# A change to a kernel

A Trainium2 kernel in raw Bass. Each change is traced through the code before it is run; then its result is given, and at the end why.

## The inputs

From the reference program:

~~~python
D_MODEL = 1024
BATCH = 1
SEQ = 256
DEPTH = 1
D_RNN = D_MODEL
RNN_BLOCKS = 16
RNN_BLOCK_W = D_RNN // RNN_BLOCKS
CONV_W = 4
LRU_C = 8.0
HEAD_DIM = 64
N_Q_HEADS = D_MODEL // HEAD_DIM
N_KV_HEADS = 4
GQA_GROUP = N_Q_HEADS // N_KV_HEADS
WINDOW = 128
ATTN_BLOCK = WINDOW
ROPE_THETA = 10000.0
Q_W = N_Q_HEADS * HEAD_DIM
KV_W = N_KV_HEADS * HEAD_DIM
D_FF = 4 * D_MODEL
PLE_DIM = 256
NORM_EPS = 1e-6
IN_WIDTHS = [D_RNN, D_RNN, Q_W, KV_W, KV_W, D_MODEL, D_MODEL]
IN_TOTAL = int(sum(IN_WIDTHS))
SPLIT_IDX = [int(v) for v in np.cumsum(IN_WIDTHS)[:-1]]
CHUNK = 64
Q_BLOCK = 128
MLA_HEADS = 8
Q_LORA = 384
KV_LORA = 256
NOPE_DIM = 64
ROPE_DIM = 32
V_DIM = 64
POOL_WIDTH = 512
POOL_WINDOWS = (2, 4, 8, 16)
N_POOL_GROUPS = len(POOL_WINDOWS)
POOL_GROUP_DIM = POOL_WIDTH // N_POOL_GROUPS
MEM_LEN = 256
MEM_HEADS = 4
MEM_HEAD_DIM = D_MODEL // MEM_HEADS
N_GROUPS = 4
EXPERTS_PER_GROUP = 8
N_EXPERTS = N_GROUPS * EXPERTS_PER_GROUP
EXPERT_FF = 256
TOP_K = 2
def setup_inputs(seed=0):
    out = dict(first_inputs(seed))
    for name, value in second_inputs(seed + 1).items():
        if name != "x":
            out[name + "_2"] = value
    return out
def setup_inputs(seed=0):
    import zlib
    import numpy as np
    out = dict(_drawn_inputs(seed))
    spreads = {}
    factors = {'g_mix': 4.034,
     'conv_b': 2.882,
     'b_rg': 8.0,
     'b_ig': 8.0,
     'q_gain': 5.504,
     'k_gain': 8.0,
     'sinks': 4.079,
     'g_ple': 8.0,
     'mix_norm_g_2': 6.359,
     'q_norm_g_2': 8.0,
     'kv_norm_g_2': 8.0,
     'xattn_norm_g_2': 8.0,
     'mem_norm_g_2': 8.0,
     'ffn_norm_g_2': 2.837,
     'b_router_group_2': 34.766,
     'b_router_expert_2': 12.628,
     'final_norm_g_2': 7.957}
    for name, (base, spread) in spreads.items():
        noise = np.random.default_rng([zlib.crc32(name.encode()), seed]).standard_normal(out[name].shape)
        drawn = base * np.exp(spread * noise) if base else spread * noise
        out[name] = __import__('jax').numpy.asarray(drawn.astype(out[name].dtype))
    for name, factor in factors.items():
        out[name] = (out[name] * factor).astype(out[name].dtype)
    return out
~~~

## The kernel

This version passes the check below. Parts that the changes do not touch are left out, as marked.

~~~python
from contextlib import ExitStack
import numpy as np
import concourse.bass as bass
from concourse import mybir
ALU = mybir.AluOpType
ACT = mybir.ActivationFunctionType
AXX = mybir.AxisListType.X
F = mybir.dt.float32
R = mybir.dt.float32r
I32 = mybir.dt.int32
S = 256
D = 1024
# ... lines 13 to 68 left out
    def mat(name, lead, k, cols, key=None):
        nk = k // 128
        for b, (c0, w) in enumerate(cols):
# ... lines 72 to 116 left out
TURNS = [("x", 8), ("mem", 8), ("m", 8), ("mlp", 8), ("p", 2), ("ple", 8), ("mix2", 8), ("q", 3), ("k", 2), ("m2", 8), ("xa", 8),
         ("ffn", 8)]
SQUARES = [("x", 2), ("mem", 2), ("w_out", 4), ("mlp", 4), ("ple", 4), ("q", 2), ("k", 2), ("w_mix_out_2", 4), ("w_xo_2", 4)]
# ... lines 120 to 137 left out
def build(nc, A, out):
    with ExitStack() as ctx:
        S = {k: ctx.enter_context(nc.semaphore(f"s_{k}")) for k in SEMAPHORES}
        PE, ACTE, DVE, POOL, SP = nc.tensor, nc.scalar, nc.vector, nc.gpsimd, nc.sync
# ... lines 142 to 159 left out
        BT = sb("BT", 2304)
        RA = sb("RA", 2080)
        RB = sb("RB", 2048)
        RC = sb("RC", 2048)
        RDK = sb("RDK", 2048)
        RD, KT = RDK[:, 0:1024], RDK[:, 1024:2048]
        TH, TL = [sbe("th0", 2048, R), 0], [sbe("tl0", 2048, R), 0]
        WH = [sbe(f"wh{i}", SLOT, R) for i in range(NW)]
        WL = [sbe(f"wl{i}", SLOT, R) for i in range(NW)]
        TH[1], TL[1] = sbe("th1", 2048, R), sbe("tl1", 2048, R)
# ... lines 170 to 172 left out
        PB = [ctx.enter_context(nc.psum_tensor(f"pb{i}", [128, 512], F)) for i in range(8)]
        def v3(t, a, n, off=0):
            return t[:, off:off + a * n].rearrange("p (a n) -> p a n", a=a)
        def cst(name, n=None, off=0):
            o = CAT[name] + off
            return CT[:, o:o + n]
# ... lines 179 to 190 left out
        U = {key: i for i, (key, _) in enumerate(units)}
# ... lines 192 to 214 left out
        def evicted(key, n=2):
# ... lines 216 to 219 left out
        TB_, SQ = starts(TURNS), starts(SQUARES)
# ... lines 221 to 236 left out
        W = [{"mx": small(8), "nm": small(8), "dn": small(8), "sk": small(8)} for i in range(2)]
# ... lines 238 to 277 left out
        def chunk(t, c, n=1):
            return t[:, 256 * c:256 * (c + n)]
# ... lines 280 to 283 left out
        SSV = {n: (S0[:, 0:1536], RC[:, 0:1536])[n % 2] for n in range(4)}
        SSV[4], SSV[5] = S0[:, 0:1536], BT[:, 512:2048]
        AREA = {n: [S0[:, 1536:1920], RC[:, 1536:1920], BT[:, 0:384], BT[:, 384:768]] if n < 4 else
                [KT[:, 0:384], KT[:, 384:768], S0[:, 1536:1920], BT[:, 0:384]] for n in range(6)}
        DST = {n: 0 if n < 4 else 4 for n in range(6)}
        def heads_of(n):
            return [4 * (n % 4) + i for i in range(4)]
        def att_lhs(n, h, t):
            if n >= 4:
                return S1[0:96, 256 * h + 128 * t:256 * h + 128 * t + 128]
            r, c = slice(64 * (h % 2), 64 * (h % 2) + 64), (h // 2) * 256 + t * 128
            return S1[r, c:c + 128]
        def att_rhs(n, h, a, b):
            if n >= 4:
                return RC[0:96, 256 * h + a:256 * h + b]
            r, c = slice(64 * (h % 2), 64 * (h % 2) + 64), (h // 4) * 256
            return KT[r, c + a:c + b]
        def att_val(n, h, t):
            return VM[:, t, h, :] if n >= 4 else KV[:, t, 256 + 64 * (h // 4):256 + 64 * (h // 4) + 64]
# ... lines 303 to 312 left out
        def load(i):
# ... lines 314 to 322 left out
            elif m >= 0 and slot(i) in ("ga", "gb", "bt"):
                SP.wait_ge(S["turn_mm"], TB_["m2"] + 8)
# ... lines 325 to 367 left out
        def sp_main():
            SP.dma_start(v3(X, 2, D), A["x"][0].rearrange("(t p) d -> p t d", p=128)).then_inc(S["d_x"], 16)
# ... lines 370 to 414 left out
        def pe_tokens(key, r, nu, which, k0, w, ready=None, at=(), first=None):
            banks = banks_of(key)
# ... lines 417 to 433 left out
        def pe_features(key, r, nu, which, ready=None, at=()):
            banks = banks_of(key)
# ... lines 436 to 474 left out
        def pe_turn(name, src, chunks, banks=(0, 1, 2, 3), step=1, ready=None, free=None):
            for c in chunks:
                b = banks[c % len(banks)]
                if ready is not None and c % 4 == 0:
                    PE.wait_ge(*ready(c))
                if c >= len(banks):
                    PE.wait_ge(S["turn_lo"], TB_[name] + c - len(banks) + 1)
                elif free is not None:
                    for f in free(b):
                        PE.wait_ge(*f)
                for t in range(2):
                    x = src[:, t, 128 * c:128 * c + 128] if step == 1 else src[:, t, c:128 * step:step]
                    m = PE.transpose(PB[b][:, 128 * t:128 * t + 128], x, ident)
                m.then_inc(S["turn_mm"], 1)
        def pe_row(rs, b):
            for t in range(2):
                m = PE.matmul(PB[b][:, 128 * t:128 * t + 128], rs[:, t:t + 1].to_broadcast([128, 128]), ident, start=True, stop=True,
                              skip_group_check=True)
            m.then_inc(S["row_mm"], 1)
        def pe_rnn_gates(c):
# ... lines 495 to 500 left out
            for j in range(2):
                m = PE.matmul(PB[b][:, 256 * j:256 * j + 256], BLOCKS[:, j, c, :], xc, start=True, stop=True, skip_group_check=True)
# ... lines 503 to 511 left out
        def pe_turn_q(j):
            b = 2 + j % 2
            PE.wait_ge(S["kq_T"], j + 1)
            for c in range(2):
                for t in range(2):
# ... lines 517 to 530 stand in the diff
                          skip_group_check=True).then_inc(S["sc_mm"], 1)
        def pe_turn_probs(n, two, scored=0):
            SS = SSV[n].rearrange("p (h n) -> p h n", h=4)
            if two == 0:
                PE.wait_ge(S["prob"], 2 * n + 2)
# ... lines 536 to 542 stand in the diff
                    PE.wait_ge(S["pt"], 4 * n + i - 1)
                for j in range(3):
# ... lines 545 to 564 stand in the diff
                hi, lo, _ = pe_weights(i)
                if r == 0:
                    PE.wait_ge(S["hid_lo"], 2 * b + 2)
                if b == 0 and r == 0:
                    PE.wait_ge(S["turn_lo"], TB_["mlp"] + 8)
                for h in range(2):
                    for t in range(2):
                        for k in range(2):
                            kk = 4 * (b % 2) + 2 * r + k
                            c = slice(kk * 256 + t * 128, kk * 256 + t * 128 + 128)
                            m = pe_mm3(PB[2 * t + h][:, :], TH[1][:, c], TL[1][:, c], hi[:, k, 512 * h:512 * h + 512],
# ... lines 576 to 579 left out
        def pe_pool():
# ... lines 581 to 583 left out
            for g in range(4):
                PE.matmul(PB[2 + g // 2][:, 256 * (g % 2):256 * (g % 2) + 256], PW[:, g, :], UP[:, g, 16:272], start=(g % 2 == 0), stop=True,
                          skip_group_check=True).then_inc(S["pool_mm"], 1)
        def pe_turn2(q, src):
            if q == 0:
                PE.wait_ge(S["qrope2"], 2)
                PE.wait_ge(S["row"], 2)
                PE.wait_ge(S["turn_lo"], TB_["k"] + 2)
# ... lines 592 to 602 left out
        def pe_m_scores(h):
# ... lines 604 to 607 left out
            elif h == 0:
                PE.wait_ge(S["turn_lo"], TB_["xa"] + 8)
# ... lines 610 to 636 left out
        def pe_main():
# ... lines 638 to 654 left out
            for b in range(2):
# ... lines 656 to 660 left out
                if b == 0:
                    PE.wait_ge(S["d_rows"], 224)
                    PE.wait_ge(S["turn_lo"], TB_["x"] + 8)
# ... lines 664 to 677 left out
                        pe_rnn_gates(6 + r)
            for b in range(4):
                for r in range(2):
                    pe_tokens(("gates", b), r, 2, 0, 0, 512, None, {4: pe_turn_k} if (b, r) == (0, 1) else ())
# ... lines 682 to 703 stand in the diff
            for b in range(2):
                for r in range(2):
                    pe_tokens(("w_rnn_proj", b), r, 2, 1, 0, 512, (lambda kk: (S["y_lo"], kk // 2 + 1)) if b == 0 else None,
                              at_proj[b, r])
            for b in range(4):
                for r in range(2):
                    if b < 2:
                        pe_features(("w_xkv_2", b), r, 2, 0, turned("mem") if b == 0 else None, at_xkv[b, r])
                    else:
                        pe_tokens(("w_xkv_2", b), r, 2, 0, 0, 512, None, at_xkv[b, r])
            def turn_m(chunks):
                pe_turn("m", v3(GA, 2, 1024), chunks, ready=lambda c: (S["merged"], 2 if c < 4 else 4),
                        free=lambda b: [(S["pt"], 16), (S["o_lo"], 8)])
            def turn_x(name, before, chunks, free=None, **how):
                pe_turn(name, v3(X, 2, D), chunks, ready=lambda c: evicted((before, c // 4)), free=free, **how)
            for b in range(2):
                for r in range(2):
                    pe_tokens(("w_attn_proj", b), r, 2, 1, 0, 512, (lambda kk: (S["o_lo"], kk + 1)) if b == 0 else None,
                              {2: lambda: pe_values(3)} if (b, r) == (0, 0) else ())
                    if (b, r) == (1, 0):
                        turn_m(range(4))
            for b in range(2):
                for r in range(2):
                    pe_tokens(("w_out", b), r, 2, 0, 0, 512, turned("m") if b == 0 else None,
                              {4: lambda: turn_m(range(4, 8))} if (b, r) == (0, 0) else ())
                    if (b, r) == (1, 0):
                        turn_x("mlp", "w_out", range(4), free=lambda b: [(S["turn_lo"], TB_["m"] + 5 + b)])
# ... lines 731 to 741 left out
            def turn_ple(chunks):
                pe_turn("ple", v3(X, 2, D), chunks, banks=(0, 2, 1, 3), ready=lambda c: (S["mlp_x"], 2 if c < 4 else 4),
                        free=lambda b: [(S["mlp_x"], 2 if b % 2 == 0 else 4)])
# ... lines 745 to 747 left out
            def turn_mix2(chunks):
                pe_turn("mix2", v3(X, 2, D), chunks, ready=lambda c: (S["ple_x"], 2 if c < 4 else 4),
                        free=lambda b: [(S["turn_lo"], TB_["ple"] + 8)])
# ... lines 751 to 760 left out
            def row_mix2():
                PE.wait_ge(*scaled("mix2"))
                PE.wait_ge(S["turn_lo"], TB_["mix2"] + 8)
                pe_row(rs_of["mix2"], 0)
            def turn_q(c):
                if c == 0:
                    PE.wait_ge(*evicted(("lat", 0)))
                    PE.wait_ge(S["turn_lo"], TB_["mix2"] + 8)
                pe_turn("q", QL, (c,), banks=(2, 3))
            def turn_k(c):
                if c == 0:
                    PE.wait_ge(*evicted(("lat", 1)))
                pe_turn("k", kvn_src, (c,), banks=(2, 3), free=lambda b: [(S["turn_lo"], TB_["q"] + 3)])
            pe_features(("lat", 2), 0, 2, 0, None, {1: lambda: turn_q(0), 2: lambda: turn_q(1), 4: lambda: turn_q(2), 5: row_mix2})
            pe_features(("lat", 2), 1, 2, 0, None, {1: lambda: turn_k(0), 2: lambda: turn_k(1)})
            for b in range(2):
                pe_tokens(("w_q_up_2", b), 0, 1, 1, 0, 384, (lambda kk: (S["turn_lo"], TB_["q"] + kk + 1)) if b == 0 else None)
            for b in range(2):
# ... lines 779 to 790 stand in the diff
                        (3, 1): {1: lambda: pe_turn_probs(5, 1), 5: lambda: pe_values(5)}}
            for b in range(4):
                for r in range(2):
# ... lines 794 to 796 left out
            def turn_m2(chunks):
                pe_turn("m2", v3(GB, 2, 1024), chunks, ready=lambda c: (S["merged"], 6 if c < 4 else 8),
                        free=lambda b: [(S["pt"], 24), (S["o_lo"], 12)])
            pe_tokens(("w_attn_branch_2", 0), 0, 1, 1, 4, 512, lambda kk: (S["o_lo"], 8 + kk - 3))
            pe_tokens(("w_attn_branch_2", 1), 0, 1, 1, 4, 512, None, {5: lambda: turn_m2(range(4))})
            for b in range(2):
                for r in range(2):
                    pe_tokens(("w_mix_out_2", b), r, 2, 1, 0, 512, turned("m2") if b == 0 else None,
                              {4: lambda: turn_m2(range(4, 8))} if (b, r) == (0, 0) else ())
                    if (b, r) == (1, 0):
                        turn_x("xa", "w_mix_out_2", range(4), free=lambda b: [(S["turn_lo"], TB_["m2"] + 5 + b)])
# ... lines 808 to 856 left out
            PE.matmul(PB[1][:, 32:96].rearrange("p (a n) -> p a n", a=2), UO[:, 128:256], both_tiles, start=False, stop=False,
                      skip_group_check=True)
            PE.matmul(PB[1][:, 64:96], UO[:, 128:256], MK[:, 32:64], start=False, stop=True, skip_group_check=True).then_inc(S["rank_mm"], 1)
# ... lines 860 to 871 left out
        def act_turn(name, chunks, gain, which, scale=1.0, c0=0, banks=(0, 1, 2, 3), free=None):
            for c in chunks:
                b = banks[c % len(banks)]
                ACTE.wait_ge(S["turn_mm"], TB_[name] + c + 1)
# ... lines 876 to 892 left out
        def act_copy_pair(key, dst, func=ACT.Copy, scale=1.0):
# ... lines 894 to 905 left out
        def act_rnn_gates(c):
# ... lines 907 to 919 left out
            for dst, k in ((S1, sp4n), (S0, sp8n)):
                ACTE.activation(chunk(dst, c), T1, ACT.Exp, bias=k[:, c:c + 1], scale=k[:, c:c + 1]).then_inc(S["gate_a"], 1)
# ... lines 922 to 927 left out
        def act_gelu_square(j):
# ... lines 929 to 936 left out
            ACTE.activation(GT_[j % 2], chunk(RB, 2 * j, 2), ACT.Square, scale=float(np.sqrt(0.044715))).then_inc(S["gelu_sq"], 1)
# ... lines 938 to 940 left out
        def act_rnn_out(j):
            ACTE.wait_ge(S["rnn_y"], j + 1)
            ACTE.activation(chunk(TH[1], 2 * j, 2), chunk(RB, 2 * j, 2), ACT.Copy).then_inc(S["y_hi"], 1)
        def act_turn_k():
            for j in range(2):
# ... lines 946 to 948 left out
                ACTE.activation(KT[:, 512 * j:512 * j + 512], PB[2 + j][:, :], ACT.Copy).then_inc(S["kq_T"], 1)
        def act_turn_q():
            ACTE.wait_ge(S["scan"], 8)
            for j in range(4):
                ACTE.wait_ge(S["kq_mm"], j + 3)
                ACTE.activation(S1[:, 512 * j:512 * j + 512], PB[2 + j % 2][:, :], ACT.Copy).then_inc(S["kq_T"], 1)
        def act_exps(n, *two):
            SS, w = SSV[n].rearrange("p (h n) -> p h n", h=4), W[n % 2]
            ACTE.wait_ge(S["negmax"], n + 1)
            for i in [i for x in two for i in (2 * x, 2 * x + 1)]:
                h = heads_of(n)[i]
                for t in range(2):
                    sl = SS[:, i, 0:128] if t == 0 else SS[:, i, 128:384]
# ... lines 962 to 966 left out
            ACTE.activation(W[n % 2]["sk"], W[n % 2]["sk"], ACT.Exp).then_inc(S["sk_exp"], 1)
        def act_probs(n, two):
            for i in (2 * two, 2 * two + 1):
# ... lines 970 to 981 stand in the diff
            if h >= 2:
                ACTE.wait_ge(S["xt_mm"], h - 1)
            for t in range(2):
# ... lines 985 to 991 left out
        def act_m_values(h):
# ... lines 993 to 995 left out
            ACTE.activation(TH[1][:, 512 * h:512 * h + 512], PB[3][:, :], ACT.Copy).then_inc(S["xo_hi"], 1)
        def act_main():
# ... lines 998 to 1010 left out
            for c in (0, 2, 4, 6):
                ACTE.wait_ge(S["turn_mm"], c + 1)
                ACTE.activation(chunk(S1, c), PB[c % 4][:, 0:256], ACT.Copy, scale=col("g_mix", c)).then_inc(S["xt_a"], 1)
            for c in (4, 6, 0, 2):
                ACTE.wait_ge(S["xt_a"], c // 2 + 1)
                ACTE.wait_ge(S["xt_d"], c // 2 + 1)
                ACTE.activation(chunk(TH[0], c, 2), chunk(S1, c, 2), ACT.Copy).then_inc(S["turn_hi"], 2)
# ... lines 1018 to 1023 left out
            for b in range(2):
                for r in range(2):
                    act_unit("x", b, r)
                    if (b, r) == (0, 0):
                        ACTE.wait_ge(S["used"], 1)
                        ACTE.wait_ge(S["turn_lo"], TB_["x"] + 8)
                        ACTE.dma_start(v3(S1, 2, D), A["mem_2"][0].rearrange("(t p) d -> p t d", p=128)).then_inc(S["d_mem"], 16)
# ... lines 1031 to 1097 left out
            ACTE.dma_start(v3(RB, 2, D), A["mem_2"][0].rearrange("(t p) d -> p t d", p=128)).then_inc(S["d_mem"], 16)
# ... lines 1099 to 1102 left out
            for t in range(2):
                ACTE.activation(v3(RB, 2, D)[:, t, :], v3(RB, 2, D)[:, t, :], ACT.Copy, scale=mrs[:, t:t + 1]).then_inc(S["mem_scaled"], 1)
            act_turn("mem", range(4), "mem_norm_g_2", 0, banks=(2, 3), free=[(S["used"], U["gates", 3, 1] + 1)])
            act_unit("w_rnn_proj", 1, 0)
            act_turn("mem", range(4, 8), "mem_norm_g_2", 0, banks=(2, 3))
# ... lines 1108 to 1113 left out
                if b < 2:
                    act_copy_pair(("w_xkv_2", b), lambda h: RA[:, (4 * b + 2 * h) * 256:(4 * b + 2 * h) * 256 + 512])
                else:
                    act_copy_pair(("w_xkv_2", b), lambda t: MV[:, t, 512 * (b - 2):512 * (b - 2) + 512])
            act_unit("w_xkv_2", 0, 0)
            act_probs(0, 0)
            act_unit("w_xkv_2", 0, 1)
            act_exps(1, 0)
            act_probs(0, 1)
            for n in (1, 2, 3):
                act_xkv(n - 1)
                act_unit("w_xkv_2", n, 0)
                act_exps(n, 1)
                act_sink(n)
                act_values(n - 1, (S["used"], U["w_rnn_proj", 1, 1] + 1) if n == 1 else None)
                act_probs(n, 0)
                act_unit("w_xkv_2", n, 1)
                if n < 3:
                    act_exps(n + 1, 0)
                act_probs(n, 1)
            act_xkv(3)
            for b in range(2):
                for r in range(2):
                    act_unit("w_attn_proj", b, r)
                    if (b, r) == (0, 0):
                        act_values(3)
                    if (b, r) == (1, 0):
                        ACTE.wait_ge(S["merged"], 2)
                        act_turn("m", range(4), None, 0, scale=0.5, free=[(S["used"], U["w_xkv_2", 3, 1] + 1)])
            for b in range(2):
                for r in range(2):
# ... lines 1145 to 1153 left out
                    if (b, r) == (1, 0):
                        act_turn("mlp", range(4), "g_mlp", 0, free=[(S["used"], U["w_out", 1, 0] + 1)])
                        act_resid_squares("w_out", 0)
            for b in range(9):
                if b < 8:
# ... lines 1159 to 1166 left out
                    for h in range(2):
                        c0 = 4 * (b % 2) + 2 * h
# ... lines 1169 to 1173 left out
                        ACTE.activation(chunk(TH[1], c0, 2), s, ACT.Copy).then_inc(S["hid_hi"], 1)
# ... lines 1175 to 1182 left out
            for b in range(2):
                act_unit("w_ple_proj", b, 0)
                act_turn("ple", range(4 * b, 4 * b + 4), "g_ple", 0, banks=(0, 2, 1, 3),
                         free=[(S["used"], U["w_up", 7, 1] + 1)])
# ... lines 1187 to 1323 left out
            def act_ffn(chunks):
                for c in chunks:
                    ACTE.wait_ge(S["turn_mm"], TB_["ffn"] + c + 1)
                    ACTE.activation(chunk(S1, c), PB[c % 4][:, 0:256], ACT.Copy, scale=col("ffn_norm_g_2", c)).then_inc(S["turn_hi"], 1)
# ... lines 1328 to 1338 left out
            for i in range(2):
                ACTE.activation(UO[:, 128 * i:128 * i + 128], cst("upper", 128, 128 * i), ACT.Copy).then_inc(S["const_r"], 1)
# ... lines 1341 to 1347 left out
        def pool_main():
            POOL.memset(ROW[:, :], 0.0).then_inc(S["zero"], 1)
            POOL.memset(RB[:, :], 0.0).then_inc(S["blocks_0"], 1)
# ... lines 1351 to 1353 left out
            POOL.wait_ge(S["turn_lo"], TB_["mem"] + 8)
            POOL.memset(UP[:, :, 0:16], 0.0).then_inc(S["zt"], 1)
            POOL.wait_ge(S["used"], ROUTER)
            POOL.memset(SEL0[:, :].bitcast(F).rearrange("p (a n) -> p a n", n=64)[:, :, CAP:64], 0.0).then_inc(S["zero"], 1)
# ... lines 1358 to 1363 left out
        def dve_lo(i):
# ... lines 1365 to 1367 left out
            DVE.tensor_tensor(lo_of(i), raw_of(i), hi_of(i).bitcast(F), ALU.subtract).then_inc(S["lo"], 1)
# ... lines 1369 to 1428 left out
        def dve_turn(name, chunks, gain, which, scale=1.0, c0=0, banks=(0, 1, 2, 3)):
            for c in chunks:
                DVE.wait_ge(S["turn_hi"], TB_[name] + c + 1)
                DVE.scalar_tensor_tensor(chunk(TL[which], c0 + c), PB[banks[c % len(banks)]][:, 0:256], col(gain, c) if gain else scale,
                                         chunk(TH[which], c0 + c).bitcast(F), ALU.mult, ALU.subtract).then_inc(S["turn_lo"], 1)
# ... lines 1434 to 1452 left out
        def dve_gelu_in(j):
            DVE.wait_ge(S["gelu_sq"], j + 1)
            DVE.scalar_tensor_tensor(GT_[j % 2], GT_[j % 2], 1.0, chunk(RB, 2 * j, 2), ALU.add, ALU.mult).then_inc(S["gelu_q"], 1)
# ... lines 1456 to 1459 left out
        def dve_scan(j):
# ... lines 1461 to 1466 left out
            for c in (2 * j, 2 * j + 1):
                DVE.tensor_tensor_scan(XR[:, c, 0:256], chunk(S1, c), XR[:, c, 0:256], 0.0, ALU.mult, ALU.add).then_inc(S["scan"], 1)
# ... lines 1469 to 1473 left out
        def dve_rnn_lo(j):
            DVE.wait_ge(S["y_hi"], j + 1)
            DVE.tensor_tensor(chunk(TL[1], 2 * j, 2), chunk(RB, 2 * j, 2), chunk(TH[1], 2 * j, 2).bitcast(F),
                              ALU.subtract).then_inc(S["y_lo"], 1)
# ... lines 1478 to 1482 left out
        def dve_rope(n, *steps):
# ... lines 1484 to 1493 left out
            for i in steps:
                if i < 4:
                    tb = TB[:, f0 + i].unsqueeze(2).to_broadcast([128, 2, nh, 32])
                    DVE.tensor_tensor(tmp[i], h[(0, 1, 1, 0)[i]], tb, ALU.mult).then_inc(S["rope_d"], 1)
                else:
                    j = i - 4
                    DVE.wait_ge(S["rope_d"], 4 * n + 4)
# ... lines 1501 to 1516 stand in the diff
            DVE.wait_ge(S["sc_add"], 4 * n + 4)
            dve_then(DVE.tensor_reduce(mx[:, 0:4], SS[:, :, 0:128], AXX, ALU.max))
            dve_then(DVE.tensor_reduce(mx[:, 4:8], SS[:, :, 128:384], AXX, ALU.max))
# ... lines 1520 to 1532 left out
            DVE.tensor_tensor(nm3, m3, nsnk[:, h0:h0 + 4].unsqueeze(1).to_broadcast([128, 2, 4]), ALU.min).then_inc(S["negmax"], 1)
            DVE.wait_ge(S["negmax"], n + 1)
            DVE.tensor_tensor(sk3, nm3, snk[:, h0:h0 + 4].unsqueeze(1).to_broadcast([128, 2, 4]), ALU.add).then_inc(S["sk"], 1)
        def dve_probs(n):
            SS, w = SSV[n].rearrange("p (h n) -> p h n", h=4), W[n % 2]
# ... lines 1538 to 1544 left out
            dve_after()
            for t in range(2):
                sl = SS[:, :, 0:128] if t == 0 else SS[:, :, 128:384]
                DVE.tensor_tensor(sl, sl, dn[:, 4 * t:4 * t + 4].unsqueeze(2).to_broadcast([128, 4, 128 * (t + 1)]),
# ... lines 1549 to 1556 stand in the diff
                o = half(g, t, b)
                DVE.scalar_tensor_tensor(o, o, 1.0, PB[banks_of((key, b))[t]][:, :], ALU.add, ALU.mult).then_inc(evicted((key, b))[0], 1)
                if into is not None:
                    i = half(into, t, b)
# ... lines 1561 to 1579 left out
        def dve_pool_means():
            sums_ = (WA[:, 0], WB[:, 0], WA[:, 2], WB[:, 2])
            dve_after()
            for g in range(4):
                dve_then(DVE.tensor_tensor(W16[:, g], sums_[g][:, 16:32], cst("count", 16, 16 * g), ALU.mult))
                DVE.scalar_tensor_tensor(UP[:, g, 32:272], sums_[g][:, 32:272], 1.0 / (2 << g), UP[:, g, 32:272], ALU.mult,
                                         ALU.subtract).then_inc(S["pooled"], 1)
            dve_after()
            for g in range(4):
                DVE.tensor_tensor(UP[:, g, 16:32], W16[:, g], UP[:, g, 16:32], ALU.subtract).then_inc(S["pooled"], 1)
# ... lines 1590 to 1622 left out
        def dve_rope2_q():
# ... lines 1624 to 1631 left out
            DVE.tensor_tensor(a_, m0, m1, ALU.subtract).then_inc(S["qrope2"], 1)
# ... lines 1633 to 1662 left out
        def dve_m_values(h):
            DVE.wait_ge(S["xo_hi"], h + 1)
            DVE.tensor_tensor(TL[1][:, 512 * h:512 * h + 512], PB[3][:, :], TH[1][:, 512 * h:512 * h + 512].bitcast(F),
                              ALU.subtract).then_inc(S["xo_lo"], 1)
# ... lines 1667 to 1692 left out
        def dve_route():
# ... lines 1694 to 1719 left out
            DVE.tensor_tensor(eg, G, b3(gm, 4), ALU.subtract).then_inc(S["route_e"], 1)
# ... lines 1721 to 1747 left out
            def low(t, r):
                DVE.wait_ge(S["xn_hi"], t + 1)
                hi, lo = [x[:, t, 2 * r:2 * r + 2] for x in XN4]
                DVE.scalar_tensor_tensor(lo, by_chunks[:, t, 2 * r:2 * r + 2], rs_of["ffn"][:, t:t + 1], hi.bitcast(F), ALU.mult,
                                         ALU.subtract).then_inc(S["xn_lo"], 1)
# ... lines 1753 to 1755 left out
            DVE.scalar_tensor_tensor(rank, PB[1][:, 0:64], 1.0, MK[:, :].bitcast(F), ALU.add, ALU.mult).then_inc(S["rank"], 1)
# ... lines 1757 to 1775 left out
            one, two = [o.rearrange("p t g n -> p t (g n)") for o in (o1, o2)]
# ... lines 1777 to 1783 left out
        def dve_main():
            DVE.wait_ge(S["d_first"], 32)
            for c in (1, 3, 5, 7):
                DVE.wait_ge(S["turn_mm"], c + 1)
                DVE.tensor_scalar(chunk(S1, c), PB[c % 4][:, 0:256], col("g_mix", c), None, ALU.mult).then_inc(S["xt_d"], 1)
            for n, c in enumerate((4, 6, 0, 2)):
                DVE.wait_ge(S["turn_hi"], 2 * n + 2)
                DVE.tensor_tensor(chunk(TL[0], c, 2), chunk(S1, c, 2), chunk(TH[0], c, 2).bitcast(F), ALU.subtract).then_inc(S["turn_lo"], 2)
            for h in range(2):
                DVE.wait_ge(S[("hi_half", "hi")[h]], 1)
                a = slice(256 * h, 256 * h + 256)
                DVE.tensor_tensor(v3(WL[1], 4, 512)[:, :, a], v3(RAW[1], 4, 512)[:, :, a], v3(WH[1], 4, 512)[:, :, a].bitcast(F),
                                  ALU.subtract).then_inc(S[("lo_half", "lo")[h]], 1)
# ... lines 1797 to 1853 left out
            DVE.wait_ge(S["square"], SQ["mem"] + 2)
# ... lines 1855 to 1917 left out
            dve_scan(3)
            dve_rnn_lo(2)
            dve_rnn_out(3)
# ... lines 1921 to 1949 stand in the diff
            for b in range(2):
                for r in range(2):
                    if (b, r) == (0, 0):
# ... lines 1953 to 1965 left out
            for b in range(9):
                if b < 8:
# ... lines 1968 to 1971 left out
                    if b == 1:
                        dve_scale("mlp", ssq["w_out"], D, rs_of["mlp"],
                                  lambda: DVE.tensor_tensor(mlp_rs2, rs_of["mlp"], rs_of["mlp"], ALU.mult))
                    for h in range(2):
                        c0 = 4 * (b % 2) + 2 * h
# ... lines 1977 to 1980 left out
                        DVE.tensor_tensor(chunk(TL[1], c0, 2), s, chunk(TH[1], c0, 2).bitcast(F), ALU.subtract).then_inc(S["hid_lo"], 1)
# ... lines 1982 to 2033 left out
            DVE.tensor_tensor(v3(rs_of["qk"], 2, 2), v3(rs_of["qk"], 2, 2), rs_of["mix2"].unsqueeze(1).to_broadcast([128, 2, 2]),
# ... lines 2035 to 2043 left out
            dve_unit("gates2", 0, 1)
            for level in (1, 2, 3):
                dve_pool_sum(level)
# ... lines 2047 to 2062 stand in the diff
            dve_unit("gates2", 2, 1)
            dve_probs(5)
            dve_values(4)
            dve_unit("gates2", 3, 0)
# ... lines 2067 to 2111 left out
            for c in (4, 6):
                DVE.wait_ge(S["turn_mm"], TB_["ffn"] + c + 1)
                DVE.tensor_scalar(chunk(S1, c), PB[c % 4][:, 0:256], col("ffn_norm_g_2", c), None, ALU.mult).then_inc(S["turn_lo"], 1)
# ... lines 2115 to 2124 left out
        def sparse(late):
# ... lines 2126 to 2148 left out
            def pe_choose(p):
# ... lines 2150 to 2161 left out
                for t in range(2):
                    c = 512 * t + 128 * (p % PS)
                    m = PE.matmul(b[:, 64 * t:64 * t + 256], SEL0[:, c:c + 128], IW[:, 192 * t:192 * t + 256], start=(t == 0), stop=(t == 1),
                                  skip_group_check=True)
# ... lines 2166 to 2376 left out
            def dve_split_weights():
# ... lines 2378 to 2381 left out
                DVE.tensor_tensor(w[:, :, 1], v3(cw, 2, 32), w[:, :, 0].bitcast(F), ALU.subtract).then_inc(S["weights"], 1)
# ... lines 2383 to 2477 left out
        def dense(late):
# ... lines 2479 to 2486 left out
            def pe_dense():
# ... lines 2488 to 2510 left out
                for kind, p in EXPERT_ORDER:
                    if kind == "in":
                        for r in range(4):
# ... lines 2514 to 2516 left out
                            for j in range(2):
                                b = 4 + 2 * j + r // 2
                                for c in range(2):
                                    for k in range(4):
                                        x = slice((4 * (r % 2) + k) * 256, (4 * (r % 2) + k) * 256 + 256)
                                        m = PE.matmul(PB[b][:, 256 * c:256 * c + 256],
                                                      w[:, j, k, 128 * c:128 * c + 128], XT[:, x],
                                                      start=(r % 2 == 0 and k == 0 and c == 0), stop=(r % 2 == 1 and k == 3),
                                                      skip_group_check=True)
# ... lines 2526 to 2529 left out
                    else:
                        for k in range(2):
# ... lines 2532 to 2536 left out
                            for bank in range(4):
                                t, h = bank // 2, bank % 2
                                for j in range(2):
                                    kk = 2 * ((2 * p + j) % 4) + k
                                    c = slice(kk * 256 + t * 128, kk * 256 + t * 128 + 128)
                                    m = PE.matmul(PB[bank][:, :], HH[:, c], w[:, j, 512 * h:512 * h + 512],
                                                  start=(p == 0 and j == 0 and k == 0), stop=(p == NP - 1 and j == 1 and k == 1),
                                                  skip_group_check=True)
# ... lines 2545 to 2648 left out
~~~

## The check

Each version is built for the chip and then run in the instruction-level simulator with its race detector on. The run must end, and the outputs must be finite and agree with the reference within bounds. A version can fail by a data race, a semaphore race, a deadlock, NaN or inf, wrong values, a read of memory that it has not written, or a refusal by the build. The simulator fills memory that was never written with NaN and refuses most reads of bytes that still belong to an earlier tile.

## Change 1, to the kernel above

~~~diff
--- before.py
+++ after.py
@@ -517,14 +517,29 @@
                     m = PE.transpose(PB[b][:, c * 256 + t * 128:c * 256 + t * 128 + 128],
                                      QK[:, t, (2 * j + c) * 128:(2 * j + c) * 128 + 128], ident)
             m.then_inc(S["kq_mm"], 1)
-        def pe_scores(n, two):
+        def pe_scores(n):
+            if n == 0:
+                PE.wait_ge(S["kq_T"], 6)
+            else:
+                PE.wait_ge(S["sc_add"], 4 * n)
+            if n == 1:
+                PE.wait_ge(S["turn_lo"], TB_["mem"] + 8)
+            if n >= 2:
+                PE.wait_ge(S["pt"], 4 * (n - 1))
+            for t in (1, 0):
+                w = 128 * (t + 1)
+                for i, h in enumerate(heads_of(n)):
+                    c = w * (i // 2)
+                    m = PE.matmul(PB[i % 2 + 2 * (1 - t)][:, c:c + w], att_lhs(n, h, t), att_rhs(n, h, 0, w), start=True, stop=True,
+                                  skip_group_check=True)
+                    if i >= 2:
+                        m.then_inc(S["sc_mm"], 1)
+        def pe_scores2(n, two):
             for i in (2 * two, 2 * two + 1):
                 h, b = heads_of(n)[i], i % 2
                 if i >= 2:
                     PE.wait_ge(S["sc_add"], 4 * n + i - 1)
-                elif n not in (0, 4):
-                    if i == 0 and n not in (1, 5):
-                        PE.wait_ge(S["pt"], 4 * (n - 2) + 4)
+                elif n == 5:
                     PE.wait_ge(S["sc_add"], 4 * (n - 1) + 3 + i)
                 PE.matmul(PB[b][:, 0:128], att_lhs(n, h, 0), att_rhs(n, h, 0, 128), start=True, stop=True, skip_group_check=True)
                 PE.matmul(PB[b][:, 128:384], att_lhs(n, h, 1), att_rhs(n, h, 0, 256), start=False, stop=True,
@@ -536,7 +551,7 @@
             if scored:
                 PE.wait_ge(S["sc_add"], scored)
             for i in (2 * two, 2 * two + 1):
-                b = (2, 0)[i % 2]
+                b = i % 2
                 if i == 0 and n not in (0, 4):
                     PE.wait_ge(S["pt"], 4 * n - 1)
                 if i >= 2:
@@ -545,20 +560,20 @@
                     m = PE.transpose(PB[b][:, 128 * j:128 * j + 128], SS[:, i, 128 * j:128 * j + 128], ident)
                 m.then_inc(S["pt_mm"], 1)
         def pe_values(n):
-            heads = list(zip(heads_of(n), AREA[n], (0, 0, 256, 256)))
+            heads = list(zip(heads_of(n), AREA[n], (2, 2, 3, 3)))
             PE.wait_ge(S["pt"], 4 * n + 4)
             if n not in (0, 4):
                 PE.wait_ge(S["o_lo"], 2 * n)
-            def part(h, PT, c0, key, tokens, start, stop):
-                rows, c = slice(64 * (h % 2), 64 * (h % 2) + 64), c0 + 128 * tokens
-                return PE.matmul(PB[3][rows, c:c + 128], att_val(n, h, key), PT[:, 128 * (key + tokens):128 * (key + tokens) + 128],
+            def part(h, PT, b, key, tokens, start, stop):
+                rows, c = slice(64 * (h % 2), 64 * (h % 2) + 64), 256 + 128 * tokens
+                return PE.matmul(PB[b][rows, c:c + 128], att_val(n, h, key), PT[:, 128 * (key + tokens):128 * (key + tokens) + 128],
                                  start=start, stop=stop, skip_group_check=True)
-            for h, PT, c0 in heads:
-                part(h, PT, c0, 0, 0, c0 == 0, True)
-            for h, PT, c0 in heads:
-                part(h, PT, c0, 0, 1, False, False)
-            for h, PT, c0 in heads:
-                part(h, PT, c0, 1, 1, False, True).then_inc(S["val_mm"], 1)
+            for h, PT, b in heads:
+                part(h, PT, b, 0, 0, True, True)
+            for h, PT, b in heads:
+                part(h, PT, b, 0, 1, False, False)
+            for h, PT, b in heads:
+                part(h, PT, b, 1, 1, False, True).then_inc(S["val_mm"], 1)
         def pe_down(b):
             for r in range(2):
                 i = U["w_down", b, r]
@@ -682,22 +697,19 @@
             def turn_mem(*chunks):
                 if chunks[0] == 0:
                     PE.wait_ge(S["mem_scaled"], 2)
-                pe_turn("mem", v3(RB, 2, D), chunks, banks=(2, 3), free=lambda b: [(S["kq_T"], 6)])
-            def scores_0():
-                PE.wait_ge(S["kq_T"], 6)
-                pe_scores(0, 0)
+                pe_turn("mem", v3(RB, 2, D), chunks, banks=(2, 3), free=lambda b: [(S["sc_add"], 4)])
             def values_0():
                 PE.wait_ge(S["turn_lo"], TB_["mem"] + 8)
                 pe_turn_probs(0, 0, 8)
             at_proj = {(0, 0): {4 + j: (lambda j=j: pe_turn_q(j)) for j in range(4)},
-                       (0, 1): {1: scores_0, 5: lambda: pe_scores(0, 1)},
+                       (0, 1): {2: lambda: pe_scores(0)},
                        (1, 0): {e: (lambda c=c: turn_mem(c)) for c, e in enumerate((1, 2, 4, 5))},
                        (1, 1): {e: (lambda c=c: turn_mem(4 + c)) for c, e in enumerate((1, 2, 4, 5))}}
-            at_xkv = {(0, 0): {0: lambda: pe_scores(1, 0), 4: lambda: pe_scores(1, 1)},
+            at_xkv = {(0, 0): {2: lambda: pe_scores(1)},
                       (0, 1): {1: values_0, 5: lambda: pe_turn_probs(0, 1)},
-                      (1, 0): {1: lambda: pe_values(0), 2: lambda: pe_scores(2, 0), 5: lambda: pe_scores(2, 1)},
+                      (1, 0): {2: lambda: (pe_values(0), pe_scores(2))},
                       (1, 1): {1: lambda: pe_turn_probs(1, 0, 12), 5: lambda: pe_turn_probs(1, 1)},
-                      (2, 0): {0: lambda: pe_values(1), 2: lambda: pe_scores(3, 0), 5: lambda: pe_scores(3, 1)},
+                      (2, 0): {2: lambda: (pe_values(1), pe_scores(3))},
                       (2, 1): {1: lambda: pe_turn_probs(2, 0, 16), 5: lambda: pe_turn_probs(2, 1)},
                       (3, 0): {0: lambda: pe_values(2)},
                       (3, 1): {2: lambda: pe_turn_probs(3, 0), 6: lambda: pe_turn_probs(3, 1)}}
@@ -779,12 +791,12 @@
                 pe_tokens(("w_kv_up_2", b), 0, 1, 1, 4, 512, (lambda kk: (S["turn_lo"], TB_["k"] + kk - 3)) if b == 0 else None)
             def scores_4():
                 PE.wait_ge(S["t2"], 8)
-                pe_scores(4, 0)
+                pe_scores2(4, 0)
             at_gates = {(0, 0): {6: lambda: pe_turn2(0, lambda t, h: QM[:, t, 96 * h:96 * h + 96])},
                         (0, 1): {5: lambda: pe_turn2(1, lambda t, h: KC[:, t, h, :])},
                         (1, 0): {4: scores_4},
-                        (1, 1): {0: lambda: pe_scores(4, 1), 3: pe_pool, 5: lambda: pe_scores(5, 0)},
-                        (2, 0): {1: lambda: pe_scores(5, 1)},
+                        (1, 1): {0: lambda: pe_scores2(4, 1), 3: pe_pool, 5: lambda: pe_scores2(5, 0)},
+                        (2, 0): {1: lambda: pe_scores2(5, 1)},
                         (2, 1): {4: lambda: (PE.wait_ge(S["pool_lo"], 4), pe_turn_probs(4, 0, 24)),
                                  6: lambda: pe_turn_probs(4, 1)},
                         (3, 0): {1: lambda: pe_values(4), 5: lambda: pe_turn_probs(5, 0)},
@@ -970,12 +982,13 @@
                 ACTE.wait_ge(S["pt_mm"], 4 * n + i + 1)
                 if n not in (0, 4):
                     ACTE.wait_ge(S["val_mm"], 4 * n)
-                ACTE.activation(AREA[n][i], PB[(2, 0)[i % 2]][:, 0:384], ACT.Copy).then_inc(S["pt"], 1)
+                ACTE.activation(AREA[n][i], PB[i % 2][:, 0:384], ACT.Copy).then_inc(S["pt"], 1)
         def act_values(n, free=None):
             ACTE.wait_ge(S["val_mm"], 4 * n + 4)
             if free is not None:
                 ACTE.wait_ge(*free)
-            ACTE.activation(chunk(TH[1], DST[n] + heads_of(n)[0] // 2, 2), PB[3][:, :], ACT.Copy).then_inc(S["o_hi"], 2)
+            for two in range(2):
+                ACTE.activation(chunk(TH[1], DST[n] + heads_of(n)[0] // 2 + two), PB[2 + two][:, 256:512], ACT.Copy).then_inc(S["o_hi"], 1)
         def act_m_exps(h):
             E, mm, dd = S0[:, 512 * (h % 2):512 * (h % 2) + 512], mx4[:, 2 * h:2 * h + 2], dn4[:, 2 * h:2 * h + 2]
             ACTE.wait_ge(S["xmax"], h + 1)
@@ -1501,16 +1514,21 @@
                     outs = [h[j]] if n < 2 else [KD.rearrange("p t (h c n) -> p t h c n", h=4, c=2)[:, :, :, c, 32 * j:32 * j + 32] for c in range(2)]
                     for o in outs:
                         DVE.tensor_tensor(o, tmp[2 * j], tmp[2 * j + 1], (ALU.subtract, ALU.add)[j]).then_inc(S["rope"], 1)
-        def dve_masked(n, two):
+        def dve_masked(n):
             SS = SSV[n].rearrange("p (h n) -> p h n", h=4)
-            if n in (2, 3) and two == 0:
+            if n in (2, 3):
                 DVE.wait_ge(S["pt_mm"], 4 * (n - 2) + 4)
+            for b, (i, w, o) in enumerate(((0, 256, 128), (1, 256, 128), (0, 128, 0), (1, 128, 0))):
+                DVE.wait_ge(S["sc_mm"], 4 * n + b + 1)
+                DVE.tensor_tensor(SS[:, i::2, o:o + w], v3(PB[b], 2, w), cst("mask1", w, o).unsqueeze(1).to_broadcast([128, 2, w]),
+                                  ALU.add).then_inc(S["sc_add"], 1)
+        def dve_masked2(n, two):
+            SS = SSV[n].rearrange("p (h n) -> p h n", h=4)
             if n == 4 and two == 0:
                 DVE.wait_ge(S["t2"], 8)
             for i in (2 * two, 2 * two + 1):
                 DVE.wait_ge(S["sc_mm"], 4 * n + i + 1)
-                DVE.tensor_tensor(SS[:, i], PB[i % 2][:, 0:384], cst("mask1" if n < 4 else "mask2", 384),
-                                  ALU.add).then_inc(S["sc_add"], 1)
+                DVE.tensor_tensor(SS[:, i], PB[i % 2][:, 0:384], cst("mask2", 384), ALU.add).then_inc(S["sc_add"], 1)
         def dve_max(n):
             SS, w = SSV[n].rearrange("p (h n) -> p h n", h=4), W[n % 2]
             mx, nm, h0 = w["mx"], w["nm"], heads_of(n)[0]
@@ -1549,8 +1567,10 @@
                                   ALU.mult).then_inc(S["prob"], 1)
         def dve_values(n):
             c = DST[n] + heads_of(n)[0] // 2
-            DVE.wait_ge(S["o_hi"], 2 * n + 2)
-            DVE.tensor_tensor(chunk(TL[1], c, 2), PB[3][:, :], chunk(TH[1], c, 2).bitcast(F), ALU.subtract).then_inc(S["o_lo"], 2)
+            for two in range(2):
+                DVE.wait_ge(S["o_hi"], 2 * n + two + 1)
+                DVE.tensor_tensor(chunk(TL[1], c + two), PB[2 + two][:, 256:512], chunk(TH[1], c + two).bitcast(F),
+                                  ALU.subtract).then_inc(S["o_lo"], 1)
         def dve_gated(key, r, b, g, into=None):
             DVE.wait_ge(S["used"], U[key, b, r] + 1)
             for t in range(2):
@@ -1921,29 +1941,25 @@
             dve_unit("gates", 3, 1)
             dve_rnn_lo(3)
             dve_unit("w_rnn_proj", 0, 0)
-            dve_masked(0, 0)
+            dve_masked(0)
             dve_unit("w_rnn_proj", 0, 1)
-            dve_masked(0, 1)
             dve_max(0)
             dve_turn("mem", range(4), "mem_norm_g_2", 0, banks=(2, 3))
             dve_gated("w_rnn_proj", 1, 0, GA)
             dve_unit("w_rnn_proj", 1, 0)
             dve_turn("mem", range(4, 8), "mem_norm_g_2", 0, banks=(2, 3))
-            dve_masked(1, 0)
             dve_unit("w_rnn_proj", 1, 1)
-            dve_masked(1, 1)
+            dve_masked(1)
             dve_probs(0)
             dve_max(1)
             dve_unit("w_xkv_2", 0, 0)
             dve_gated("w_rnn_proj", 1, 1, GA)
             dve_unit("w_xkv_2", 0, 1)
             for n in (1, 2, 3):
-                if n < 3:
-                    dve_masked(n + 1, 0)
                 dve_probs(n)
                 dve_values(n - 1)
                 if n < 3:
-                    dve_masked(n + 1, 1)
+                    dve_masked(n + 1)
                     dve_max(n + 1)
                 dve_unit("w_xkv_2", n, 0)
                 dve_unit("w_xkv_2", n, 1)
@@ -2047,16 +2063,16 @@
             dve_pool_means()
             dve_unit("gates2", 1, 0)
             DVE.wait_ge(S["t2"], 8)
-            dve_masked(4, 0)
-            dve_masked(4, 1)
+            dve_masked2(4, 0)
+            dve_masked2(4, 1)
             dve_unit("gates2", 1, 1)
             dve_max(4)
             for g in range(4):
                 DVE.wait_ge(S["pool_hi"], g // 2 * 2 + 2)
                 DVE.scalar_tensor_tensor(chunk(TL[1], g), PB[2 + g // 2][:, 256 * (g % 2):256 * (g % 2) + 256], col("pool_scale_2", g),
                                          chunk(TH[1], g).bitcast(F), ALU.mult, ALU.subtract).then_inc(S["pool_lo"], 1)
-            dve_masked(5, 0)
-            dve_masked(5, 1)
+            dve_masked2(5, 0)
+            dve_masked2(5, 1)
             dve_max(5)
             dve_unit("gates2", 2, 0)
             dve_probs(4)
~~~

### Trace

1. Hunks in order.
- `pe_scores(n)`, n 0..3: eight matmuls; t=1 into PB[0], PB[1] (width 256), t=0 into PB[2], PB[3] (width 128); waits on kq_T, sc_add, turn_lo, pt.
- `pe_scores2`: old body for n 4, 5.
- `pe_turn_probs`: banks (2,0) become (0,1).
- `pe_values`: output to PB[2], PB[3] columns 256:512.
- PE schedule: `turn_mem` frees on sc_add 4; scores calls merged; `pe_values(n)` paired with `pe_scores(n+2)`.
- at_gates: renames.
- `act_probs`, `act_values`: new banks; o_hi 1+1.
- `dve_masked(n)`: four reads, PB[0..3]; `dve_masked2` for n 4, 5.
- `dve_values`: two reads, o_lo 1+1.
- DVE schedule: merged calls, renames.

2. Layout of scores. With `c = w * (i // 2)`, t=1: i=0 PB0[0:256], i=1 PB1[0:256], i=2 PB0[256:512], i=3 PB1[256:512]. t=0: i=0 PB2[0:128], i=1 PB3[0:128], i=2 PB2[128:256], i=3 PB3[128:256]. Increments come at i=2,3 of each t: sc_mm 4n+1 completes PB0, 4n+2 PB1, 4n+3 PB2, 4n+4 PB3. The Trainium skill, "TensorE: Matmul & The Clock Gate", states that matmuls end in program order, so each increment covers the earlier half of its bank. `dve_masked` waits `4 * n + b + 1` for PB[b]; `SS[:, i::2, o:o + w]` pairs heads i, i+2 with `v3(PB[b], 2, w)`. The mask slices at offset 128 (width 256) and 0 (width 128) match the old 384 layout. Each instruction has one PSUM input. `start=True` clears bits, not data, and nothing accumulates here.

3. Do different row tiles share a bank? `att_lhs` rows follow h%2, and the bank follows i%2 = h%2, so each bank sees a single row tile.

4. Values. Heads 0,1 write PB2 partitions 0:64 and 64:128, heads 2,3 likewise PB3. The first `part` has start=True on its own quadrants, clearing bits over the bank; columns 384:512 then overwrite with start=False, and the third loop accumulates. `act_values` copies PB[2+two][256:512] to chunk base+two, matching the old PB3 halves. o_hi and o_lo still rise by 2 per n; val_mm by 4.

5. ACT against DVE on PB2/PB3. `dve_values` two=0 waits o_hi 2n+1 and reads PB2 while ACT copies PB3: different banks. two=1 waits 2n+2. Both increments come from ACT's in-order queue, so each count has one meaning.

6. Banks before scores(0). kq_T 6 means ACT has copied all q turns out of PB2/PB3. PB0/PB1 were written by the old scores_0 under the same wait at event 1 of the same unit; now event 2. `turn_mem` waits sc_add 4, the DVE read of PB3 and, by FIFO, PB2. sc_add 4 needs sc_mm 4, issued earlier on PE, and `dve_masked(0)` stands where `dve_masked(0, 0)` stood.

7. scores(1). Waits sc_add 4 (PB0/PB1 free) and turn_lo mem+8 (PB2/PB3 free). On DVE `dve_turn("mem", range(4, 8))` precedes `dve_masked(1)`. `dve_unit("w_rnn_proj", 1, 1)` now stands before `dve_masked(1)`; its body is left out, and it already preceded the old `dve_masked(1, 1)`. PE needs sc_add 8 first at `pe_turn_probs(0, 0, 8)`, as before.

8. Probability turns into PB0/PB1. `scored` 8, 12, 16 equals all four masked reads of scores(n+1), so PB0/PB1 are free. For i>=2 the wait pt 4n+i-1 is the ACT copy of i-2, the same bank. For i=0, pt 4n-1 frees PB0 only. Does i=1 on PB1 need pt 4n? n=1: PE earlier ran `pe_values(0)`, waiting pt 4; n=2, 3 follow `pe_values(1)` (pt 8) and `pe_values(2)` (pt 12); n=5 follows `pe_values(4)` (pt 20). For n=3 sc_add 16 was waited at probs(2); for n=5 sc_add 24 at probs(4). Each is covered.

9. The pair at (1,0): `(pe_values(0), pe_scores(2))`. `pe_values(0)` waits pt 4 and writes PB2/PB3 columns 256:512; masked(1) reads of those banks are done through sc_add 8. Its increments reach val_mm 4. `pe_scores(2)` waits `sc_add` 8 and `pt` 4, both already met, and issues four matmuls into PB0/PB1, then four into PB2[0:256] and PB3[0:256]. Meanwhile `act_values(0, used w_rnn_proj 1,1)` waits only `val_mm` 4 and reads PB2[256:512], then PB3[256:512]; `dve_values(0)` follows on o_hi 1, 2. Is either read ordered against the t=0 score writes?

10. PE side: `pe_scores(2)` has no wait on o_hi or o_lo; the first such wait is `o_lo` 2 in `pe_values(1)`, later. ACT side: before `act_values(0)` come `act_xkv(0)`, `act_unit("w_xkv_2", 1, 0)`, `act_exps(1, 1)`, `act_sink(1)`. Exps wait negmax 2, from scores(1). xkv (0) evacuation needs unit (0,1), earlier than event 2 of unit (1,0). None follows sc_mm 11 or 12. DVE side: the new loop order is `dve_probs(1)`, `dve_values(0)`, `dve_masked(2)`, so `dve_values(0)` precedes the sc_mm waits. So PE writes PB2 columns 0:256, all 128 partitions, unordered with ACT and DVE reads of PB2 columns 256:512; the same for PB3. The bytes are disjoint. The Trainium skill, "PSUM — Partial Sum Buffer", states that two engines on one bank and quadrant collide even at different addresses. This is an unordered bank conflict. In the old code PB3 held values alone.

11. A second pairing: `dve_masked(2)` reads PB2[0:256] after `dve_values(0)`, which waited o_hi 2, so ACT's reads are finished by then. That pair is ordered. The conflict of step 10 repeats at (2,0) with `pe_values(1)`, `pe_scores(3)`.

12. Could the schedule hang earlier? `pe_scores(3)` waits sc_add 12 and pt 8, both passed by probs(1) and values(1). `pe_values(1)` at event 2 waits o_lo 2, produced before masked(2), which probs(1) already needed. `dve_masked(2)` waits pt_mm 4, from probs(0, 1). No cycle is formed by these lines.

13. After attention. `turn_m` frees on pt 16 and o_lo 8, covering PB0..3. For n=4: probs wait pool_lo 4 and sc_add 24; `pe_values(4)` comes after that pool_lo wait, so PB2 is free of pool reads. `pe_scores2` for n=5 keeps its sc_add wait. Which banks `banks_of` gives the weight units is left out.

14. Weighing. Indices, counts and accumulation flags are consistent, and no deadlock was found. The one fault is the missing order between the t=0 matmuls of `pe_scores(2)` into PB2/PB3 and the reads of those banks by `act_values(0)` and `dve_values(0)`. The missing order holds on every schedule; only the detector's granularity, bank or byte, could let it through. The forecast is a PSUM bank conflict reported as a data race at xkv unit (1,0).

Verdict before the run: it fails with a data race (chance of passing: 27 in 100).

### Result

The version failed with a data race.

~~~text
PsumBankConflict: PSUM bank conflict (core 0): Activation READ(pb2) and the earlier PE WRITE(pb2) both use PSUM bank 2, partitions 0-31, and nothing orders them: the earlier instruction is PE instruction #1023 and engine Activation is only synchronized with PE instructions through #1016.
Prior Instruction I-1484 :  PE Matmult out=[dt.float32@pb2_set+128:[[512, 128], [1, 128]]] in=[dt.float32@RDK_set+1536:[[2048, 64], [1, 128]], dt.float32@S1_set+1280:[[2048, 64], [1, 128]]] start_tensor_calc=True stop_tensor_calc=True tile_size=(64, 128) tile_position=(0, 0)  update:S[s_sc_mm]++1
Current Instruction I-5202 : ACT Activation wait:S[s_used]>=26 out=[dt.float32r@th1_set:[[2048, 128], [1, 256]]] in=[dt.float32@pb2_set+256:[[512, 128], [1, 256]], 0, 1, 0] func=ActivationFunctionType.Copy  update:S[s_o_hi]++1
~~~

## Trying a fix

Steps 9 and 10 found it: PE #1023, the matmul to `pb2_set+128` with `sc_mm`, is head i=2 of the t=0 group in `pe_scores(2)`, and the Activation read at `pb2_set+256` is `act_values(0)`. Seven matmuls separate #1016 from #1023, so ACT is ordered only through `val_mm` 4.

~~~diff
--- before.py
+++ after.py
@@ -528,4 +528,6 @@
                 PE.wait_ge(S["pt"], 4 * (n - 1))
             for t in (1, 0):
+                if t == 0 and n >= 2:
+                    PE.wait_ge(S["o_lo"], 2 * (n - 1))
                 w = 128 * (t + 1)
                 for i, h in enumerate(heads_of(n)):
~~~

`o_lo` 2 or 4 proves that both DVE reads, and through `o_hi` both ACT reads, of PB2 and PB3 are over before `pe_scores(2)` or `pe_scores(3)` writes there. The risk is a deadlock: `act_unit` and `dve_unit` are left out. The message shows ACT reaching `act_values(0)` with nothing needed beyond PE #1016, and `dve_values(n - 2)` precedes `dve_masked(n)`, so a cycle is unlikely. A later hidden bank conflict remains possible. Chance of passing: 85 in 100.

The patched version passed the check.

The run confirms that the `o_lo` wait orders both reported sides and that no deadlock or further fault follows in the simulator; the patched version was not run on a chip. It cures the fault and keeps the merged scores and the new banks. It gives up the overlap of the t=0 matmuls with those reads. PB2 alone needs one count less. The forecast of no deadlock rested on the left-out bodies of `act_unit` and `dve_unit`; the run, not the printed code, settles it. By the numbers in the message, #1023 is the seventh instruction after #1016, so six lie between them, not seven.

## Why change 1 failed

The rule is that two engines on one PSUM bank and quadrant need ordering, even where their columns are disjoint. The message and the Trainium skill, "PSUM — Partial Sum Buffer", agree on it. Before the change the scores used only PB0 and PB1, so no score matmul could meet a read of the values.

On a chip, overlap in time raises `PSUM_COLLISION` and can give wrong reads.

The trace in hindsight. Steps 9 and 10 decided it, with the right cause. The result settles step 14's doubt: between two engines in PSUM, the detector works by bank and quadrant, not by byte.

Step 9, "waits only `val_mm` 4", is false: `act_values(0)` also waits on `used`, 26 in the message, which orders nothing against the matmuls of `pe_scores(2)`. The step names that wait only in the call it quotes. Step 10, "PB3 held values alone", is false: `pe_turn_q` and `turn_mem` also wrote PB3, earlier; it was the scores that stayed out of it.

Step 10's claim about `act_xkv(0)`, step 7's `dve_unit` and step 13's `banks_of` rested on left-out lines. The message reports neither the DVE pair nor the repeat at (2,0) in step 11; the patched version closes both with `o_lo` 2 and 4.

To carry over. When a change packs a second matmul output into free columns of a PSUM bank in raw Bass, list every ACT and DVE access to that bank in the quadrants that the matmul writes. Check that semaphores order each of them before or after the new matmul, directly or through another engine, since accesses to disjoint columns of one bank and quadrant can still collide.
